# A change to a kernel

A Trainium2 kernel in Tile. Each change is traced through the code before it is run; then its result is given, and at the end why.

## The inputs

From the reference program:

~~~python
D_MODEL = 1024
BATCH = 1
SEQ = 1024
DEPTH = 1
CTX_LEN = 256
GRID_W = 64
D_CONV = 1024
CONV_W = 3
N_HEADS = 8
DK = 64
DV = 128
D_MLSTM = N_HEADS * DV
D_FF = 4 * D_MODEL
CHUNK = 128
N_DIR = 2
N_BRANCH = 2
EPS = 1e-6
STATE_SPLITS = (N_HEADS * DK, D_MLSTM, N_DIR * N_HEADS, N_DIR * N_HEADS)
REST_SPLITS = (N_HEADS * DK, D_MLSTM, D_CONV, D_CONV, D_CONV, N_BRANCH * D_MODEL)
COL_SPLITS = STATE_SPLITS + REST_SPLITS
D_IN = sum(COL_SPLITS)
N_STATE_COLS = sum(STATE_SPLITS)
COL_OFFSETS = tuple(np.cumsum(COL_SPLITS)[:-1].tolist())
STATE_OFFSETS = tuple(np.cumsum(STATE_SPLITS)[:-1].tolist())
F_GATE_OFFSET = N_HEADS * DK + D_MLSTM + N_DIR * N_HEADS
kernel_name = "hybrid_conv_mlstm_prefix_dit"
_drawn_inputs = setup_inputs
def setup_inputs(seed: int = 0) -> dict:
    key = jax.random.key(seed)
    ks = jax.random.split(key, 20)
    def nrm(k, shape, s):
        return jax.random.normal(k, shape, jnp.float32) * s
    b_in = nrm(ks[7], (DEPTH, D_IN), 0.02)
    b_in = b_in.at[:, F_GATE_OFFSET:F_GATE_OFFSET + N_DIR * N_HEADS].add(
        jnp.tile(jnp.linspace(3.0, 6.0, N_HEADS), N_DIR))
    return {
        "x": nrm(ks[0], (BATCH, SEQ, D_MODEL), 1.0),
        "c": nrm(ks[1], (BATCH, D_MODEL), 1.0),
        "ctx": nrm(ks[2], (BATCH, CTX_LEN, D_MODEL), 1.0),
        "c_ctx": nrm(ks[3], (D_MODEL,), 1.0),
        "w_mod": nrm(ks[4], (DEPTH, D_MODEL, 6 * D_MODEL), 0.5 * D_MODEL ** -0.5),
        "b_mod": nrm(ks[5], (DEPTH, 6 * D_MODEL), 0.02),
        "norm1_w": 1.0 + nrm(ks[6], (DEPTH, D_MODEL), 0.02),
        "w_in": nrm(ks[8], (DEPTH, D_MODEL, D_IN), D_MODEL ** -0.5),
        "b_in": b_in,
        "conv_w": nrm(ks[9], (DEPTH, CONV_W, D_CONV), 0.5),
        "mlstm_norm_w": 1.0 + nrm(ks[10], (DEPTH, D_MLSTM), 0.02),
        "w_conv_out": nrm(ks[11], (DEPTH, D_CONV, D_MODEL), D_CONV ** -0.5),
        "w_mlstm_out": nrm(ks[12], (DEPTH, D_MLSTM, D_MODEL), D_MLSTM ** -0.5),
        "w_out": nrm(ks[13], (DEPTH, D_MODEL, D_MODEL), D_MODEL ** -0.5),
        "norm2_w": 1.0 + nrm(ks[14], (DEPTH, D_MODEL), 0.02),
        "w_ff1": nrm(ks[15], (DEPTH, D_MODEL, D_FF), D_MODEL ** -0.5),
        "w_ff2": nrm(ks[16], (DEPTH, D_FF, D_MODEL), D_FF ** -0.5),
        "final_norm_w": 1.0 + nrm(ks[17], (D_MODEL,), 0.02),
    }
def setup_inputs(seed=0):
    import zlib
    import numpy as np
    out = dict(_drawn_inputs(seed))
    spreads = {}
    factors = {'ctx': 24.792,
     'c_ctx': 27.344,
     'norm1_w': 6.798,
     'mlstm_norm_w': 64.0,
     'norm2_w': 48.784,
     'final_norm_w': 8.045,
     'w_mlstm_out': 3.082}
    for name, (base, spread) in spreads.items():
        noise = np.random.default_rng([zlib.crc32(name.encode()), seed]).standard_normal(out[name].shape)
        drawn = base * np.exp(spread * noise) if base else spread * noise
        out[name] = __import__('jax').numpy.asarray(drawn.astype(out[name].dtype))
    for name, factor in factors.items():
        out[name] = (out[name] * factor).astype(out[name].dtype)
    return out
~~~

## The kernel

This version passes the check below. Parts that the changes do not touch are left out, as marked.

~~~python
from contextlib import ExitStack
import concourse.bass as bass
import concourse.tile as tile
from concourse import mybir
from concourse._compat import with_exitstack
F32 = mybir.dt.float32
F32R = mybir.dt.float32r
AF = mybir.ActivationFunctionType
ALU = mybir.AluOpType
PSUM = bass.MemoryType.PSUM
P = 128
D = 1024
KT = 8
T = 1024
TT = 8
NCTX = 2
H = 8
NF = 32
EPS = 1e-6
NPG = 38
NPG2 = 3
U_K, U_Q, U_O, U_X, U_GC, U_GB, U_MA, U_MB = 0, 4, 8, 16, 24, 32, 40, 48
# ... lines 23 to 29 stand in the diff
CST = {}
_off = 0
for _name, _n in (("ident", 128), ("mask", 256), ("ones", 128), ("ident2", 128), ("flip", 128), ("dsel", 128), ("t2", 64), ("e", 16), ("selh", 8), ("selht", 128), ("comb", 2)):
    if _name == "ident2":
        NCST0 = _off
    CST[_name] = (_off, _n)
    _off += _n
NCST = _off
@with_exitstack
def tile_block(ctx: ExitStack, tc: tile.TileContext, x, cx, w_mod, w_v0, w_v, w_unit, w_conv, w_mls, w_o, w_f1, w_f2, cols_d, rows_d, cst_d, out):
    nc = tc.nc
    V, A, G, PE, SY = nc.vector, nc.scalar, nc.gpsimd, nc.tensor, nc.sync
    cpool = ctx.enter_context(tc.tile_pool(name="cpool", bufs=1))
    pg = ctx.enter_context(tc.tile_pool(name="pg", bufs=NPG))
    ws = ctx.enter_context(tc.tile_pool(name="ws", bufs=2))
    uid = [0]
    def nm(s):
        uid[0] += 1
        return f"{s}_{uid[0]}"
    def page(shape, dt=F32, name="pg"):
        return pg.tile(shape, dt, tag="pg", name=nm(name))
    def half(name):
        return ws.tile([P, 512], F32, tag="half", name=nm(name), bufs=4)
    cols = cpool.tile([P, NCOL], F32, name="cols")
    cst0 = cpool.tile([P, NCST0], F32, name="cst0")
    cst1 = page([P, NCST - NCST0], name="cst1")
    def col(name, i=0, n=1):
        o = COLS[name][0] + i
        return cols[:, o : o + n]
    def C(name):
        o, n = CST[name]
        if o < NCST0:
            return cst0[:, o : o + n]
        return cst1[:, o - NCST0 : o - NCST0 + n]
    ident, flip = C("ident"), C("flip")
    mask = C("mask").rearrange("p (d t) -> p d t", d=2)
    def split(src, hi, lo, eng_hi=None, eng_lo=None):
        if eng_hi is V:
            V.tensor_copy(hi, src)
        else:
            A.activation(hi, src, AF.Copy)
        (eng_lo or G).tensor_tensor(lo, src, hi.bitcast(F32), op=ALU.subtract)
    def load_w(src, eng_lo=None, eng_hi=None):
        n = 1024
        st = ws.tile([P, n], F32, tag="wst", name=nm("wst"))
        SY.dma_start(st, src)
        hi = ws.tile([P, n], F32R, tag="whi", name=nm("whi"))
        lo = ws.tile([P, n], F32R, tag="wlo", name=nm("wlo"))
        split(st, hi, lo, eng_hi, eng_lo)
        return hi, lo
    pumps = []
    def pump(n=1):
        for _ in range(n):
            while pumps:
                try:
                    next(pumps[0])
                    break
                except StopIteration:
                    pumps.pop(0)
    def drain():
        while pumps:
            pump()
    SY.dma_start(cols, cols_d)
    ps_es = ExitStack()
    wm = ps_es.enter_context(tc.tile_pool(name="wm", bufs=2))
    psg = ps_es.enter_context(tc.tile_pool(name="psg", bufs=4, space=PSUM))
    psm = ps_es.enter_context(tc.tile_pool(name="psm", bufs=1, space=PSUM))
    def bank(tag="g"):
        if tag == "g":
            return psg.tile([P, 512], F32, tag="g", name=nm("psg"))
        return psm.tile([P, 512], F32, tag=tag, name=nm("ps" + tag), bufs=2 if tag == "m" else 1)
    sig = cpool.tile([P, 16], F32, name="sig")
    A.activation(sig, col("c2", 0, 16), AF.Sigmoid)
    sil = cpool.tile([P, 8, 2], F32, name="sil")
    V.tensor_tensor(sil, col("c2", 0, 16).rearrange("p (v k) -> p k v", v=2), sig.rearrange("p (v k) -> p k v", v=2), op=ALU.mult)
    sil4 = cpool.tile([P, 8, 4], F32R, name="sil4")
    V.tensor_copy(sil4[:, :, 0:2], sil)
    V.tensor_tensor(sil4[:, :, 2:4], sil, sil4[:, :, 0:2].bitcast(F32), op=ALU.subtract)
    eps_c = cpool.tile([P, 1], F32, name="eps_c")
    V.memset(eps_c, EPS)
    xs = {}
    def load_x(t, src):
# ... lines 112 to 152 stand in the diff
        sd = ws.tile([P, 1], F32, tag="sd", name=nm("sd"))
        A.activation(sd, ss, AF.Sqrt, bias=eps_c, scale=1.0 / D)
# ... lines 155 to 197 stand in the diff
        for k in range(KT):
            wk = [w[0][:, k * P : (k + 1) * P], w[1][:, k * P : (k + 1) * P]]
            for i, (a, b) in enumerate(PASS):
                for hf in range(2):
                    PE.matmul(o[hf], wk[a], act[b][k][:, hf * 512 : hf * 512 + 512], start=k == 0 and i == 0, stop=k == KT - 1 and i == 2)
# ... lines 203 to 208 stand in the diff
    SY.dma_start(gb, rows_d[0:1, 1024:1056].to_broadcast([P, 32]))
    kb8 = cpool.tile([P, 4], F32, name="kb8")
    V.tensor_scalar(kb8, col("unit_b", U_K, 4), 0.125, None, op0=ALU.mult)
    gz = page([P, 8, 32], name="gz")
    gzc = page([P, 2, 32], name="gzc")
    def proj_v(p):
        n = 288 if p == 0 else 256
        kper = 3 if p == 0 else 4
        wts = {}
        for i0 in range(0, KT, kper):
            kn = min(kper, KT - i0)
            if p == 0:
                st = page([P, kper, n], F32, "v0s")
                SY.dma_start(st[:, :kn, :], w_v0[:, i0 : i0 + kn, :])
                hi = page([P, kper, n], F32R, "v0h")
                lo = page([P, kper, n], F32R, "v0l")
                split(st[:, :kn, :], hi[:, :kn, :], lo[:, :kn, :], eng_lo=V)
            else:
                hi, lo = load_w(w_v[p - 1, :, i0 * 256 : (i0 + kn) * 256])
                hi = hi.rearrange("p (k n) -> p k n", n=256)
                lo = lo.rearrange("p (k n) -> p k n", n=256)
            for k in range(kn):
                wts[i0 + k] = (hi[:, k, :], lo[:, k, :])
        va = [page([P, 8, 129], name="va") for _ in range(2)]
        vc = [wm.tile([P, 2, 129], F32, tag="vc", name=nm("vc"), bufs=4) for _ in range(2)]
        for t_ in va + vc:
            G.memset(t_[:, :, 128:129], 1.0)
        for c in range(8 + 2):
            o = bank()
            for k in range(KT):
                if c < 8:
                    acts = [hT[i][k][:, c * P : (c + 1) * P] for i in range(2)]
                else:
                    cc = (k % 4) * 256 + (c - 8) * P
                    acts = [(hch, hcl)[i][k // 4][:, cc : cc + P] for i in range(2)]
                for i, (a, b) in enumerate(((0, 0), (0, 1), (1, 0))):
                    PE.matmul(o[:, :n], acts[a], wts[k][b], start=k == 0 and i == 0, stop=k == KT - 1 and i == 2)
            for hh in range(2):
                dst = va[hh][:, c, 0:128] if c < 8 else vc[hh][:, c - 8, 0:128]
                V.tensor_tensor(dst, o[:, hh * P : (hh + 1) * P], vb[:, p * 256 + hh * P : p * 256 + hh * P + P], op=ALU.add)
            if p == 0:
                dst = gz[:, c, :] if c < 8 else gzc[:, c - 8, :]
                V.tensor_tensor(dst, o[:, 256:288], gb, op=ALU.add)
# ... lines 252 to 260 stand in the diff
        o = bank()
        for k in range(KT):
            for i, (a, b) in enumerate(PASS):
                PE.matmul(o[:, :256], w[a][:, k * P : (k + 1) * P], (hch, hcl)[b][k // 4][:, cs_(k)], start=k == 0 and i == 0, stop=k == KT - 1 and i == 2)
# ... lines 265 to 273 stand in the diff
                    A.activation(
                        q2[hh][dd * 64 : dd * 64 + 64, hf * 512 : hf * 512 + 512], o[hf][hh * 64 : hh * 64 + 64, :],
                        AF.Identity, bias=col("unit_b", U_Q + p)[hh * 64 : hh * 64 + 64, :],
                    )
        return q2
    gt = {}
    for n_ in ("a", "nm", "wk", "gd"):
        gt[n_] = cpool.tile([P, 2, 8, 8], F32, name="gt_" + n_)
    wkc = cpool.tile([P, 2, 2, 8], F32, name="wkc")
    md = cpool.tile([P, 2, 8, 8], F32, name="md")
    def log_sig(f, lf, shape):
        n = shape
        t1, t2, t3 = [page([P, 512], name="ls")[: n[0], : n[1]] for _ in range(3)]
        V.tensor_scalar(t1, f, -1.0, None, op0=ALU.mult)
        V.tensor_tensor(t1, t1, f, op=ALU.min)
        A.activation(t1, t1, AF.Exp)
        V.tensor_scalar(t2, t1, 1.0, None, op0=ALU.add)
        V.tensor_scalar(t3, t2, -1.0, None, op0=ALU.add)
        V.tensor_tensor(t1, t1, t3, op=ALU.subtract)
        V.reciprocal(t3, t2)
        V.tensor_tensor(t1, t1, t3, op=ALU.mult)
        A.activation(t2, t2, AF.Ln)
        V.tensor_tensor(t1, t1, t2, op=ALU.add)
        V.scalar_tensor_tensor(lf, f, 0.0, t1, op0=ALU.min, op1=ALU.subtract)
    def gates():
        IF = cst1[:, 0:256]
        rc = {}
        for gi, n_ in ((0, "i"), (1, "f")):
            r = page([P, 2, 2, 128], name="rc" + n_)
            rc[n_] = r
            for c in range(2):
                for d in range(2):
                    o = bank("u")
                    PE.matmul(o[0:8, 0:256], gzc[:, c, gi * 16 + d * 8 : gi * 16 + d * 8 + 8], IF, start=True, stop=True)
                    V.tensor_copy(r[0:8, d, c if d == 0 else 1 - c, :], o[0:8, d * 128 : d * 128 + 128])
        ci = rc["i"].rearrange("p d c t -> p (d c t)")[0:8, :]
        cf = rc["f"].rearrange("p d c t -> p (d c t)")[0:8, :]
        lf = page([P, 512], name="lfc")[0:8, :]
        log_sig(cf, lf, (8, 512))
        zero = page([P, 256], name="zero")
        G.memset(zero, 0.0)
        pk = page([P, 2, 512], name="pk")
        bsc = pk[0:8, 0, :]
        ac = pk[0:8, 1, :]
        am = page([P, 512], name="am")[0:8, :]
        m0 = cpool.tile([P, 2], F32, name="m0")
        nmul = cpool.tile([P, 2], F32, name="nmul")
        for d in range(2):
            s_ = slice(d * 256, d * 256 + 256)
            V.tensor_tensor_scan(bsc[:, s_], lf[:, s_], zero[0:8, :], 0.0, op0=ALU.add, op1=ALU.add)
        V.tensor_tensor(ac, ci, bsc, op=ALU.subtract)
        for d in range(2):
            V.tensor_reduce(m0[0:8, d : d + 1], ac[:, d * 256 : d * 256 + 256], axis=mybir.AxisListType.X, op=ALU.max)
        V.tensor_scalar(m0[0:8, :], m0[0:8, :], 0.0, None, op0=ALU.max)
        V.tensor_scalar(nmul[0:8, :], m0[0:8, :], -1.0, None, op0=ALU.mult)
        V.tensor_tensor(m0[0:8, :], m0[0:8, :], bsc.rearrange("p (d t) -> p d t", d=2)[:, :, 255], op=ALU.add)
        for d in range(2):
            s_ = slice(d * 256, d * 256 + 256)
            A.activation(am[:, s_], ac[:, s_], AF.Exp, bias=nmul[0:8, d : d + 1])
# ... lines 333 to 358 left out
        rows = {}
        for gi, n_ in ((0, "i"), (1, "f")):
            g2 = small((2, 8, 8))
# ... lines 362 to 372 left out
        a_ = small((128,))
        V.tensor_tensor(a_, rows["i"], b_, op=ALU.subtract)
        at = small((128,))
# ... lines 376 to 396 left out
        V.tensor_reduce(mpr, sel, axis=mybir.AxisListType.X, op=ALU.add)
# ... lines 398 to 400 left out
        mu = small((128,))
        V.tensor_scalar(mu, at, mpr, None, op0=ALU.max)
        V.tensor_scalar(q4[:, 1], mu, -1.0, None, op0=ALU.mult)
        A.activation(q4[:, 2], a_, AF.Exp, bias=q4[:, 1, 127:128])
        V.tensor_tensor(b_, b_, mu, op=ALU.add)
        A.activation(q4[:, 3], b_, AF.Exp, scale=-1.0)
        dec = small((1,))
        A.activation(dec, mpr, AF.Exp, bias=q4[:, 1, 127:128])
# ... lines 409 to 411 left out
        tmp = small((4, 64))
# ... lines 413 to 430 left out
    for t_ in wqz:
        G.memset(t_, 0.0)
    def mlstm(p, va, vc, kT, kcT, q2):
# ... lines 434 to 436 left out
        for c in range(2):
            kt_ = bank("u")
            PE.transpose(kt_[:, 0:128], kcT[:, c * P : (c + 1) * P], ident)
            kw = wm.tile([P, 2, 2, 64], F32, tag="kw", name=nm("kw"))
# ... lines 441 to 444 left out
        for hh in range(2):
            for c in range(2):
                PE.matmul(uo[:, hh * 129 : hh * 129 + 129], kwc[c][:, hh].rearrange("p d k -> p (d k)"), vc[hh][:, c, :], start=c == 0, stop=c == 1)
        for hh in range(2):
# ... lines 449 to 452 left out
        for c in range(8):
            kt_ = bank("u")
            PE.transpose(kt_[:, 0:128], kT[:, c * P : (c + 1) * P], ident)
            kw = wm.tile([P, 2, 2, 64], F32, tag="kw", name=nm("kw"))
# ... lines 457 to 474 left out
        for c in range(8):
            for hh in range(2):
# ... lines 477 to 484 left out
                mv = mt[:, 128:384].rearrange("p (d t) -> p d t", d=2)
# ... lines 486 to 512 left out
                A.activation(n0, hs[hh][:, c, :], AF.Square, accum_out=ssq[hh][:, c : c + 1])
                yield
        for hh in range(2):
            h = 2 * p + hh
            A.activation(ssq[hh], ssq[hh], AF.Sqrt, bias=eps_c, scale=1.0 / 128)
            V.reciprocal(ssq[hh], ssq[hh])
            hT_ = hs[hh].rearrange("p c v -> p (c v)")
            for c0 in range(0, 8, 4):
                b = bank("u")
                for c in range(c0, c0 + 4):
                    A.activation(hs[hh][:, c, :], hs[hh][:, c, :], AF.Copy, scale=ssq[hh][:, c : c + 1])
                    PE.transpose(b[:, (c - c0) * P : (c - c0 + 1) * P], hs[hh][:, c, :], ident)
                A.activation(hT_[:, c0 * P : c0 * P + 512], b, AF.Copy, scale=col("mn", h))
                if c0:
# ... lines 527 to 537 stand in the diff
            f(o[hf], slice(hf * 512, hf * 512 + 512))
    Bh, Bl = [], []
    def o_unit(h):
        w = load_w(w_unit[U_O + h])
        o = gemm_unit(w, hT)
        while hsT[h] is None:
            pump(1)
        hi, lo = page([P, T], F32R, "Bh"), page([P, T], F32R, "Bl")
        def f(b, s):
            sg = half("sg")
            A.activation(sg, b, AF.Sigmoid, bias=col("unit_b", U_O + h))
            V.tensor_tensor(sg, sg, hsT[h][:, s], op=ALU.mult)
            split(sg, hi[:, s], lo[:, s], eng_lo=V)
        evac2(o, f)
        Bh.append(hi)
        Bl.append(lo)
    for h in range(H):
        o_unit(h)
    drain()
    B = (Bh, Bl)
    ps_es.close()
    psg = ctx.enter_context(tc.tile_pool(name="psg2", bufs=8, space=PSUM))
    pg2 = ctx.enter_context(tc.tile_pool(name="pg2", bufs=NPG2))
# ... lines 561 to 574 stand in the diff
        gated(w_mls, U_MB, B, n, lambda b, sg, s: V.tensor_tensor(t[:, s], b, sg, op=ALU.mult))
        t2.append(t)
    Ah, Al, Af = [], [], []
    def split_a():
        hi, lo = page([P, T], F32R, "Ah"), page([P, T], F32R, "Al")
        split(Af.pop(0), hi, lo)
        Ah.append(hi)
        Al.append(lo)
    for j in range(KT):
        w = load_w(w_unit[U_X + j])
        o = gemm_unit(w, hT)
# ... lines 586 to 592 stand in the diff
        av = a.rearrange("p (r t) -> p r t", t=64)
        uv = xin.rearrange("p (r t) -> p r t", t=64)
# ... lines 595 to 607 stand in the diff
            G.tensor_tensor(t2[n][:, s], t2[n][:, s], sg, op=ALU.add)
        gated(w_conv, U_MA, (Ah, Al), n, f)
    Mh, Ml = [], []
    for n in range(KT):
        hi, lo = page([P, T], F32R, "Mh"), page([P, T], F32R, "Ml")
# ... lines 613 to 679 stand in the diff
        for k in range(KT):
# ... lines 681 to 729 stand in the diff
        k, n = w.shape
        return np.ascontiguousarray(w.reshape(KT, P, n // P, P).transpose(2, 1, 0, 3).reshape(n // P, P, KT * P))
    def colv(v):
        return v.reshape(-1, P).T
    w_in, b_in = i["w_in"][0], i["b_in"][0]
    o = {}
    o["x"] = i["x"][0]
    o["cx"] = i["ctx"][0]
    o["w_mod"] = i["w_mod"][0]
    wv = w_in[:, 512:1536]
    v0 = np.concatenate([wv[:, 0:256], w_in[:, 1536:1568]], axis=1)
    o["w_v0"] = v0.reshape(KT, P, 288).transpose(1, 0, 2)
    o["w_v"] = wv[:, 256:].reshape(KT, P, 3, 256).transpose(2, 1, 0, 3).reshape(3, P, KT * 256)
    reg = [(0, 512), (1568, 512), (2080, 1024), (3104, 1024), (4128, 1024), (5152, 1024), (6176, 2048)]
    o["w_unit"] = units(np.concatenate([w_in[:, s : s + n] for s, n in reg], axis=1))
    o["w_conv"] = units(i["w_conv_out"][0])
    o["w_mls"] = units(i["w_mlstm_out"][0])
    o["w_o"] = i["w_out"][0].reshape(4, 2, P, 2, 512).transpose(3, 0, 2, 1, 4).reshape(2, 4, P, 1024)
    o["w_f1"] = units(i["w_ff1"][0])
    o["w_f2"] = i["w_ff2"][0]
    bm = i["b_mod"][0].reshape(6, D)
    parts = {
# ... lines 752 to 762 stand in the diff
    j_ = np.where(d_ == 0, c_, 7 - c_)
    s, t = r[:, None], r[None, :]
    selht = np.zeros((P, P))
    selht[:8] = (h_[None, :] == np.arange(8)[:, None])
    comb = np.zeros((P, 2))
    comb[[0, 2], 0] = 1
    comb[[1, 3], 1] = 1
    cst = {
        "ident": eye, "ident2": eye, "flip": eye[::-1], "dsel": (d_[:, None] == d_[None, :]) * 1.0,
        "t2": (r[:, None] % 64 == np.arange(64)[None, :]) * 1.0,
        "e": (d_[:, None] * 8 + j_[:, None] == np.arange(16)[None, :]) * 1.0,
        "selh": (h_[:, None] == np.arange(8)[None, :]) * 1.0,
        "mask": np.concatenate([np.where(s <= t, 0.0, -3e38), np.where(s >= t, 0.0, -3e38)], axis=1),
        "selht": selht, "comb": comb, "ones": np.ones((P, P)),
# ... lines 777 to 779 left out
def kernel(**inputs):
# ... lines 781 to 787 left out
    for name, a in _layout({k: _np.asarray(v) for k, v in inputs.items()}).items():
        arrays[f"in_{name}_dram"] = a
        args.append(nc.dram_tensor(f"in_{name}_dram", a.shape, _mybir.dt.from_np(a.dtype), kind="ExternalInput").ap())
    args.append(nc.dram_tensor("out_0_dram", (T, D), F32, kind="ExternalOutput").ap())
# ... lines 792 to 795 left out
~~~

## The check

Each version is built for the chip and then run in the instruction-level simulator with its race detector on. The run must end, and the outputs must be finite and agree with the reference within bounds. A version can fail by a data race, a semaphore race, a deadlock, NaN or inf, wrong values, a read of memory that it has not written, or a refusal by the build. The simulator fills memory that was never written with NaN and refuses most reads of bytes that still belong to an earlier tile. Tile gives a tile its slot at its first write; tiles of one tag take their slots in the order in which the code first writes them, while other ready work may be reordered; a deadlock over slots is found when the kernel is built.

## Change 1, to the kernel above

~~~diff
--- before.py
+++ after.py
@@ -23,7 +23,7 @@
 NUNIT = 56
 COLS = {}
 _off = 0
-for _name, _n in (("unit_b", NUNIT), ("n1", 8), ("n2", 8), ("mn", 8), ("cw", 24), ("bmod", 32), ("c2", 16)):
+for _name, _n in (("unit_b", NUNIT), ("n1", 8), ("n2", 8), ("mn", 8), ("cw", 24), ("bmod", 48), ("c2", 16)):
     COLS[_name] = (_off, _n)
     _off += _n
 NCOL = _off
@@ -112,41 +112,22 @@
         xt = page([P, D], name="x")
         SY.dma_start(xt, src)
         return xt
+    def wide(st, eng_hi=None, eng_lo=None):
+        hi, lo = page([P, 1024], F32R, "whi"), page([P, 1024], F32R, "wlo")
+        split(st, hi, lo, eng_hi, eng_lo)
+        return hi, lo
+    def load_wide(src, **kw):
+        st = page([P, 1024], name="wst")
+        SY.dma_start(st, src)
+        return wide(st, **kw)
+    def load_wide_s(src, **kw):
+        st = ws.tile([P, 1024], F32, tag="wst", name=nm("wst"))
+        SY.dma_start(st, src)
+        return wide(st, **kw)
     for t in range(4):
         xs[t] = load_x(t, x[t * P : (t + 1) * P, :])
     SY.dma_start(cst0, cst_d[:, :NCST0])
-    SY.dma_start(cst1, cst_d[:, NCST0:])
-    mrow = [bank() for _ in range(4)]
-    for k in range(KT):
-        for s in range(2):
-            hi, lo = load_w(w_mod[k * P : (k + 1) * P, s * D : (s + 1) * D], eng_lo=V)
-            for hf in range(2):
-                o = mrow[2 * s + hf][0:4, :]
-                PE.matmul(o, sil4[:, k, :], hi[:, hf * 512 : hf * 512 + 512], start=k == 0, stop=False)
-                PE.matmul(o, sil4[:, k, :], lo[:, hf * 512 : hf * 512 + 512], start=False, stop=k == KT - 1)
-    mrow_sb = page([P, 1024], name="mrow")
-    mrow_sb2 = page([P, 1024], name="mrow2")
-    for i in range(4):
-        dst = (mrow_sb, mrow_sb2)[i // 2][0:4, (i % 2) * 512 : (i % 2) * 512 + 512]
-        if i % 2:
-            A.copy(dst, mrow[i][0:4, :])
-        else:
-            V.tensor_copy(dst, mrow[i][0:4, :])
-    mcol = bank("u")
-    for i in range(16):
-        PE.matmul(mcol[:, 2 * i : 2 * i + 2], (mrow_sb, mrow_sb2)[i // 8][0:4, (i % 8) * P : (i % 8 + 1) * P], C("comb")[0:4, :], start=True, stop=True)
-    mc = mcol[:, 0:32].rearrange("p (i v) -> p v i", v=2)
-    shv = cpool.tile([P, 2, 8], F32, name="shv")
-    scv = cpool.tile([P, 2, 8], F32, name="scv")
-    for v in range(2):
-        V.tensor_tensor(shv[:, v, :], mc[:, v, 0:8], col("bmod", 0, 8), op=ALU.add)
-        V.tensor_tensor(scv[:, v, :], mc[:, v, 8:16], col("bmod", 8, 8), op=ALU.add)
-        V.scalar_tensor_tensor(scv[:, v, :], scv[:, v, :], 1.0, col("n1", 0, 8), op0=ALU.add, op1=ALU.mult)
-    for t in range(4, 8):
-        xs[t] = load_x(t, x[t * P : (t + 1) * P, :])
-    for t in range(NCTX):
-        xs[8 + t] = load_x(8 + t, cx[t * P : (t + 1) * P, :])
-    def rstd_of(xt, tag):
+    def rstd_of(xt):
         ss = ws.tile([P, 1], F32, tag="ss", name=nm("ss"))
         junk = page([P, D], name="junk")
         A.activation(junk, xt, AF.Square, accum_out=ss)
@@ -155,43 +136,63 @@
         rs = ws.tile([P, 1], F32, tag="rs", name=nm("rs"))
         V.reciprocal(rs, sd)
         return rs
-    def norm_rows(groups, nt, h32, gname):
-        for gi, tiles in groups:
-            hats = []
-            for t in tiles:
-                rs = rstd_of(xs[t], gname)
-                V.tensor_scalar(xs[t], xs[t], rs, None, op0=ALU.mult)
-                hats.append(xs[t])
-            for k in range(KT):
-                b = bank()
-                for j, xh in enumerate(hats):
-                    PE.transpose(b[:, j * P : (j + 1) * P], xh[:, k * P : (k + 1) * P], ident)
-                n = len(hats) * P
-                yield gi, k, b[:, :n]
-    hh_, hl_ = [], []
+    xT = [page([P, T], name="xT") for _ in range(KT)]
+    cT = [page([P, 4, 256], name="cT") for _ in range(2)]
+    def rows_to_features(tiles, dst):
+        for t in tiles:
+            rs = rstd_of(xs[t])
+            V.tensor_scalar(xs[t], xs[t], rs, None, op0=ALU.mult)
+        for k in range(KT):
+            b = bank()
+            for j, t in enumerate(tiles):
+                PE.transpose(b[:, j * P : (j + 1) * P], xs[t][:, k * P : (k + 1) * P], ident)
+            A.copy(dst(k), b[:, : len(tiles) * P])
+    mcol = bank("u")
+    mc = mcol[:, 0:64].rearrange("p (i v) -> p i v", v=4)
+    V.memset(mcol[:, 0:64], 0.0)
+    n = 0
     for k in range(KT):
-        hh_.append(page([P, T], F32R, "hh"))
-        hl_.append(page([P, T], F32R, "hl"))
-    def modulate_split(b, hi, lo, s, sh, n, i):
-        tmp = half("mtmp")
-        if i % 2:
-            A.activation(tmp[:, :n], b, AF.Identity, scale=s, bias=sh)
-        else:
-            V.tensor_scalar(tmp[:, :n], b, s, sh, op0=ALU.mult, op1=ALU.add)
-        if i % 2:
-            V.tensor_copy(hi, tmp[:, :n])
-        else:
-            A.activation(hi, tmp[:, :n], AF.Copy)
-        (G if i % 2 else V).tensor_tensor(lo, tmp[:, :n], hi.bitcast(F32), op=ALU.subtract)
-    for gi, k, b in norm_rows([(0, range(0, 4)), (1, range(4, 8))], 512, None, "x"):
-        sl = slice(gi * 512, gi * 512 + 512)
-        modulate_split(b, hh_[k][:, sl], hl_[k][:, sl], scv[:, 0, k : k + 1], shv[:, 0, k : k + 1], 512, k)
+        for s in range(2):
+            hi, lo = load_wide(w_mod[k * P : (k + 1) * P, s * D : (s + 1) * D], eng_lo=G if n % 3 == 2 else V)
+            for i in range(KT):
+                for w_ in (hi, lo):
+                    PE.matmul(mc[:, s * 8 + i, :], w_[:, i * P : (i + 1) * P], sil4[:, k, :], start=n == 0 and i == 0 and w_ is hi, stop=k == KT - 1 and w_ is lo)
+            n += 1
+        if k == 2:
+            rows_to_features(range(0, 4), lambda k: xT[k][:, 0:512])
+    wk0 = load_wide(w_unit[U_K], eng_lo=V)
+    wq0 = load_wide(w_unit[U_Q])
+    for t in range(4, 8):
+        xs[t] = load_x(t, x[t * P : (t + 1) * P, :])
+    for t in range(NCTX):
+        xs[8 + t] = load_x(8 + t, cx[t * P : (t + 1) * P, :])
+    SY.dma_start(cst1, cst_d[:, NCST0:])
+    mcs = half("mcs")[:, 0:64].rearrange("p (i v) -> p i v", v=4)
+    V.tensor_copy(mcs, mc)
+    mod1 = cpool.tile([P, 2, 2, 8], F32, name="mod1")
+    mv = mcs.rearrange("p (s k) v -> p v s k", s=2)
+    V.tensor_tensor(mod1, mv[:, 0:2], mv[:, 2:4], op=ALU.add)
+    for v in range(2):
+        V.tensor_tensor(mod1[:, v].rearrange("p s k -> p (s k)"), mod1[:, v].rearrange("p s k -> p (s k)"), col("bmod", 0, 16), op=ALU.add)
+        V.scalar_tensor_tensor(mod1[:, v, 1], mod1[:, v, 1], 1.0, col("n1", 0, 8), op0=ALU.add, op1=ALU.mult)
+    hh_ = [page([P, T], F32R, "hh") for _ in range(KT)]
+    hl_ = [page([P, T], F32R, "hl") for _ in range(KT)]
+    def modulate_split(src, hi, lo, sh, sc, i, keep=None):
+        n = src.free_size()
+        tmp = keep if keep is not None else half("mtmp")[:, :n]
+        V.tensor_scalar(tmp, src, sc, sh, op0=ALU.mult, op1=ALU.add)
+        if hi is not None:
+            A.activation(hi, tmp, AF.Copy)
+            (G if i % 2 else V).tensor_tensor(lo, tmp, hi.bitcast(F32), op=ALU.subtract)
+    def mod_half(g):
+        sl = slice(g * 512, g * 512 + 512)
+        for k in range(KT):
+            modulate_split(xT[k][:, sl], hh_[k][:, sl], hl_[k][:, sl], mod1[:, 0, 0, k : k + 1], mod1[:, 0, 1, k : k + 1], k)
+    mod_half(0)
     hch = [page([P, 1024], F32R, "hch") for _ in range(2)]
     hcl = [page([P, 1024], F32R, "hcl") for _ in range(2)]
     def cs_(k):
         return slice((k % 4) * 256, (k % 4) * 256 + 256)
-    for gi, k, b in norm_rows([(0, range(8, 10))], 256, None, "c"):
-        modulate_split(b, hch[k // 4][:, cs_(k)], hcl[k // 4][:, cs_(k)], scv[:, 1, k : k + 1], shv[:, 1, k : k + 1], 256, k)
     PASS = ((0, 0), (0, 1), (1, 0))
     def gemm_unit(w, act, banks=None, pumpn=1):
         o = [bank(), bank()]
@@ -203,6 +204,19 @@
             pump(pumpn)
         return o
     hT = (hh_, hl_)
+    def gemm_half(w, act, hf, o):
+        for k in range(KT):
+            for i, (a, b) in enumerate(PASS):
+                for w_, o_ in zip(w, o):
+                    PE.matmul(o_, w_[a][:, k * P : (k + 1) * P], act[b][k][:, hf * 512 : hf * 512 + 512], start=k == 0 and i == 0, stop=k == KT - 1 and i == 2)
+    kq0 = [[bank(), bank()], [bank(), bank()]]
+    gemm_half((wk0, wq0), hT, 0, kq0[0])
+    rows_to_features(range(4, 8), lambda k: xT[k][:, 512:1024])
+    mod_half(1)
+    gemm_half((wk0, wq0), hT, 1, kq0[1])
+    rows_to_features(range(8, 10), lambda k: cT[k // 4][:, k % 4, :])
+    for k in range(KT):
+        modulate_split(cT[k // 4][:, k % 4, :], hch[k // 4][:, cs_(k)], hcl[k // 4][:, cs_(k)], mod1[:, 1, 0, k : k + 1], mod1[:, 1, 1, k : k + 1], k)
     vb = page([P, 1024], name="vb")
     SY.dma_start(vb, rows_d[0:1, 0:1024].to_broadcast([P, 1024]))
     gb = wm.tile([P, 32], F32, name="gb", bufs=1)
@@ -252,9 +266,9 @@
             pump(1)
         return va, vc
     def proj_k(p):
-        w = load_w(w_unit[U_K + p])
+        w = load_w(w_unit[U_K + p]) if p else wk0
         kT = page([P, T], name="kT")
-        o = gemm_unit(w, hT)
+        o = gemm_unit(w, hT) if p else [kq0[0][0], kq0[1][0]]
         for hf in range(2):
             A.activation(kT[:, hf * 512 : hf * 512 + 512], o[hf], AF.Identity, bias=kb8[:, p : p + 1], scale=0.125)
         kcT = wm.tile([P, 256], F32, tag="kcT", name=nm("kcT"))
@@ -265,9 +279,8 @@
         A.activation(kcT, o[:, :256], AF.Identity, bias=kb8[:, p : p + 1], scale=0.125)
         return kT, kcT
     def proj_q(p):
-        w = load_w(w_unit[U_Q + p])
         q2 = [page([P, T], name="q2") for _ in range(2)]
-        o = gemm_unit(w, hT)
+        o = gemm_unit(load_w(w_unit[U_Q + p]), hT) if p else [kq0[0][1], kq0[1][1]]
         for hf in range(2):
             for hh in range(2):
                 for dd in range(2):
@@ -527,11 +540,15 @@
                     hsT[h] = hT_
                 yield
     for p in range(4):
-        va, vc = proj_v(p)
-        if p == 0:
+        if p:
+            va, vc = proj_v(p)
+            kT, kcT = proj_k(p)
+            q2 = proj_q(p)
+        else:
+            kT, kcT = proj_k(p)
+            q2 = proj_q(p)
+            va, vc = proj_v(p)
             pumps.append(gates())
-        kT, kcT = proj_k(p)
-        q2 = proj_q(p)
         pumps.append(mlstm(p, va, vc, kT, kcT, q2))
     def evac2(o, f):
         for hf in range(2):
@@ -561,14 +578,40 @@
     def page2(shape, dt=F32, name="pg2"):
         return pg2.tile(shape, dt, tag="pg2", name=nm(name))
     def gated(w_proj, mu, act, n, f):
-        w = load_w(w_proj[n])
-        oy = gemm_unit(w, act)
-        w = load_w(w_unit[mu + n])
-        om = gemm_unit(w, hT)
+        om = gemm_unit(load_w(w_unit[mu + n]), hT, pumpn=0)
+        sg = [half("sg") for _ in range(2)]
         for hf in range(2):
-            sg = half("sg")
-            A.activation(sg, om[hf], AF.Sigmoid, bias=col("unit_b", mu + n))
-            f(oy[hf], sg, slice(hf * 512, hf * 512 + 512))
+            A.activation(sg[hf], om[hf], AF.Sigmoid, bias=col("unit_b", mu + n))
+        oy = gemm_unit(load_w(w_proj[n]), act, pumpn=0)
+        for hf in range(2):
+            f(oy[hf], sg[hf], slice(hf * 512, hf * 512 + 512))
+        pump(2)
+    m2 = cpool.tile([P, 4, 8], F32, name="m2")
+    def mod_rest():
+        for s in range(4):
+            acc = page([P, D], name="macc")
+            for k in range(KT):
+                st = pg2.tile([P, D], F32, tag="mst", name=nm("mst"), bufs=1)
+                SY.dma_start(st, w_mod[k * P : (k + 1) * P, (s + 2) * D : (s + 3) * D])
+                if k == 0:
+                    V.tensor_scalar(acc, st, sil[:, k, 0:1], None, op0=ALU.mult)
+                else:
+                    V.scalar_tensor_tensor(acc, st, sil[:, k, 0:1], acc, op0=ALU.mult, op1=ALU.add)
+                yield
+            b = bank()
+            for k in range(KT):
+                PE.matmul(b[:, 2 * k : 2 * k + 2], acc[:, k * P : (k + 1) * P], C("ones")[:, 0:2], start=True, stop=True)
+            V.tensor_tensor(m2[:, s], b[:, 0:16].rearrange("p (k v) -> p k v", v=2)[:, :, 0], col("bmod", 16 + 8 * s, 8), op=ALU.add)
+        V.scalar_tensor_tensor(m2[:, 2], m2[:, 2], 1.0, col("n2", 0, 8), op0=ALU.add, op1=ALU.mult)
+    def grow(s):
+        g = page([P, D], name="grow")
+        for hf in range(2):
+            b = bank()
+            for k in range(4):
+                PE.transpose(b[:, k * P : (k + 1) * P], m2[:, s, 4 * hf + k : 4 * hf + k + 1].to_broadcast([P, P]), ident)
+            A.copy(g[:, hf * 512 : hf * 512 + 512], b)
+        return g
+    pumps.append(mod_rest())
     t2 = []
     for n in range(KT):
         t = page2([P, T], name="t2") if n < NPG2 else page([P, T], name="t2")
@@ -586,7 +629,8 @@
         xin = page([P, T], name="xin")
         evac2(o, lambda b, s: A.activation(xin[:, s], b, AF.Identity, bias=col("unit_b", U_X + j)))
         w = load_w(w_unit[U_GC + j])
-        o = gemm_unit(w, hT)
+        o = gemm_unit(w, hT, pumpn=0)
+        pump(3)
         evac2(o, lambda b, s: V.scalar_tensor_tensor(xin[:, s], b, col("unit_b", U_GC + j), xin[:, s], op0=ALU.add, op1=ALU.mult))
         a = page([P, T], name="cva")
         V.tensor_scalar(a, xin, col("cw", 8 + j), None, op0=ALU.mult)
@@ -595,13 +639,14 @@
         V.scalar_tensor_tensor(av[:, :, 1:64], uv[:, :, 0:63], col("cw", j), av[:, :, 1:64], op0=ALU.mult, op1=ALU.add)
         V.scalar_tensor_tensor(av[:, :, 0:63], uv[:, :, 1:64], col("cw", 16 + j), av[:, :, 0:63], op0=ALU.mult, op1=ALU.add)
         w = load_w(w_unit[U_GB + j])
-        o = gemm_unit(w, hT)
+        o = gemm_unit(w, hT, pumpn=0)
         evac2(o, lambda b, s: V.scalar_tensor_tensor(a[:, s], b, col("unit_b", U_GB + j), a[:, s], op0=ALU.add, op1=ALU.mult))
         Af.append(a)
         if j < 4:
             split_a()
     while Af:
         split_a()
+    drain()
     for n in range(KT):
         def f(b, sg, s):
             V.tensor_tensor(sg, b, sg, op=ALU.mult)
@@ -613,67 +658,35 @@
         split(t2[n], hi, lo, eng_lo=V if n % 2 else G)
         Mh.append(hi)
         Ml.append(lo)
-    def mod_section(s):
-        acc = page([P, D], name="macc")
-        for k in range(KT):
-            st = ws.tile([P, D], F32, tag="wst", name=nm("mst"))
-            SY.dma_start(st, w_mod[k * P : (k + 1) * P, s * D : (s + 1) * D])
-            if k == 0:
-                V.tensor_scalar(acc, st, sil[:, k, 0:1], None, op0=ALU.mult)
-            else:
-                V.scalar_tensor_tensor(acc, st, sil[:, k, 0:1], acc, op0=ALU.mult, op1=ALU.add)
-        return acc
-    def mod_row(s, ri):
-        acc = mod_section(s)
-        g = page([P, D], name="grow")
-        SY.dma_start(g, rows_d[0:1, ri : ri + D].to_broadcast([P, D]))
+    g1 = grow(0)
+    x1 = [None] * TT
+    h2f = [page([P, 2, 512], name="h2f") for _ in range(4)]
+    h2h = [page([P, T], F32R, "h2h") for _ in range(KT)]
+    h2l = [page([P, T], F32R, "h2l") for _ in range(KT)]
+    h2 = (h2h, h2l)
+    for tg in range(2):
+        for t in range(4 * tg, 4 * tg + 4):
+            x1[t] = page2([P, D], name="x1") if t < NPG2 else page([P, D], name="x1")
+            SY.dma_start(x1[t], x[t * P : (t + 1) * P, :])
         for hf in range(2):
             s_ = slice(hf * 512, hf * 512 + 512)
-            b = bank()
-            PE.matmul(b, C("ones"), acc[:, s_], start=True, stop=True)
-            V.tensor_tensor(g[:, s_], b, g[:, s_], op=ALU.add)
-        return g
-    def mod_cols(s, ci, dst):
-        acc = mod_section(s)
-        b = bank()
-        for k in range(KT):
-            PE.matmul(b[:, 2 * k : 2 * k + 2], acc[:, k * P : (k + 1) * P], C("ones")[:, 0:2], start=True, stop=True)
-        V.tensor_tensor(dst, b[:, 0:16].rearrange("p (k v) -> p k v", v=2)[:, :, 0], col("bmod", ci, 8), op=ALU.add)
-    g1 = mod_row(2, 1056)
-    sh2 = cpool.tile([P, 8], F32, name="sh2")
-    sc2 = cpool.tile([P, 8], F32, name="sc2")
-    mod_cols(3, 16, sh2)
-    mod_cols(4, 24, sc2)
-    V.scalar_tensor_tensor(sc2, sc2, 1.0, col("n2", 0, 8), op0=ALU.add, op1=ALU.mult)
-    x1 = []
-    for t in range(TT):
-        xt = page2([P, D], name="x1") if t < NPG2 else page([P, D], name="x1")
-        SY.dma_start(xt, x[t * P : (t + 1) * P, :])
-        x1.append(xt)
-    for hf in range(2):
-        s_ = slice(hf * 512, hf * 512 + 512)
-        wt = []
-        for q in range(4):
-            st = ws.tile([P, 1024], F32, tag="wst", name=nm("wst"))
-            SY.dma_start(st, w_o[hf, q])
-            hi, lo = page([P, 1024], F32R, "woh"), page([P, 1024], F32R, "wol")
-            split(st, hi, lo)
-            wt.append((hi, lo))
-        for t in range(TT):
-            b = bank()
-            for k in range(KT):
-                ks = slice((k % 2) * 512, (k % 2) * 512 + 512)
-                for i, (a_, w_) in enumerate(PASS):
-                    PE.matmul(b, (Mh, Ml)[a_][k][:, t * P : (t + 1) * P], wt[k // 2][w_][:, ks], start=k == 0 and i == 0, stop=k == KT - 1 and i == 2)
-            tmp = half("otmp")
-            V.tensor_tensor(tmp, b, g1[:, s_], op=ALU.mult)
-            G.tensor_tensor(x1[t][:, s_], x1[t][:, s_], tmp, op=ALU.add)
-    h2h = [page([P, T], F32R, "h2h") for _ in range(KT)]
-    h2l = [page([P, T], F32R, "h2l") for _ in range(KT)]
-    for g in range(2):
+            bs = [bank() for _ in range(4)]
+            for q in range(4):
+                w = load_w(w_o[hf, q])
+                for kk in range(2):
+                    k = 2 * q + kk
+                    for j, b in enumerate(bs):
+                        t = 4 * tg + j
+                        for i, (a_, w_) in enumerate(PASS):
+                            PE.matmul(b, (Mh, Ml)[a_][k][:, t * P : (t + 1) * P], w[w_][:, kk * 512 : kk * 512 + 512], start=k == 0 and i == 0, stop=k == KT - 1 and i == 2)
+            for j, b in enumerate(bs):
+                t = 4 * tg + j
+                tmp = half("otmp")
+                V.tensor_tensor(tmp, b, g1[:, s_], op=ALU.mult)
+                (G if j % 2 else V).tensor_tensor(x1[t][:, s_], x1[t][:, s_], tmp, op=ALU.add)
         hats = []
-        for t in range(4 * g, 4 * g + 4):
-            rs = rstd_of(x1[t], "n2")
+        for t in range(4 * tg, 4 * tg + 4):
+            rs = rstd_of(x1[t])
             xh = page([P, D], name="xh")
             V.tensor_scalar(xh, x1[t], rs, None, op0=ALU.mult)
             hats.append(xh)
@@ -681,49 +694,68 @@
             b = bank()
             for j, xh in enumerate(hats):
                 PE.transpose(b[:, j * P : (j + 1) * P], xh[:, k * P : (k + 1) * P], ident)
-            s_ = slice(g * 512, g * 512 + 512)
-            modulate_split(b, h2h[k][:, s_], h2l[k][:, s_], sc2[:, k : k + 1], sh2[:, k : k + 1], 512, k)
-    h2 = (h2h, h2l)
-    g2 = mod_row(5, 1056 + 1024)
+            sl = slice(tg * 512, tg * 512 + 512)
+            if tg == 0:
+                modulate_split(b, None, None, m2[:, 1, k : k + 1], m2[:, 2, k : k + 1], k, keep=h2f[k // 2][:, k % 2, :])
+            else:
+                modulate_split(b, h2h[k][:, sl], h2l[k][:, sl], m2[:, 1, k : k + 1], m2[:, 2, k : k + 1], k)
+        if tg == 0:
+            w1_0 = [load_wide(w_f1[f]) for f in range(4)]
+    for k in range(KT):
+        split(h2f[k // 2][:, k % 2, :], h2h[k][:, 0:512], h2l[k][:, 0:512], eng_lo=G if k % 2 else V)
+    g2 = grow(3)
     NB = 4
+    fw = None
     for blk in range(NF // NB):
-        fh, fl, w2 = [], [], []
-        for f in range(NB):
-            w = load_w(w_f1[blk * NB + f])
-            o = gemm_unit(w, h2)
-            hi, lo = page([P, T], F32R, "fh"), page([P, T], F32R, "fl")
-            def f2(b, s):
-                r = half("relu")
-                A.activation(r, b, AF.Relu)
-                A.activation(r, r, AF.Square)
-                split(r, hi[:, s], lo[:, s], eng_hi=V)
-            evac2(o, f2)
-            fh.append(hi)
-            fl.append(lo)
-        for f in range(NB):
-            st = ws.tile([P, 1024], F32, tag="wst", name=nm("wst"))
-            fi = blk * NB + f
-            SY.dma_start(st, w_f2[fi * P : (fi + 1) * P, :])
-            hi, lo = page([P, 1024], F32R, "w2h"), page([P, 1024], F32R, "w2l")
-            split(st, hi, lo)
-            w2.append((hi, lo))
-        for t in range(TT):
-            o = [bank(), bank()]
+        fh = [page([P, T], F32R, "fh") for _ in range(NB)]
+        fl = [page([P, T], F32R, "fl") for _ in range(NB)]
+        w2 = []
+        def relu2(f, b, hf):
+            s = slice(hf * 512, hf * 512 + 512)
+            r = half("relu")
+            A.activation(r, b, AF.Relu)
+            A.activation(r, r, AF.Square)
+            split(r, fh[f][:, s], fl[f][:, s], eng_hi=V, eng_lo=V)
+        def load_w2(f):
+            w2.append(load_wide_s(w_f2[(blk * NB + f) * P : (blk * NB + f + 1) * P, :]))
+        if blk == 0:
+            for hf in range(2):
+                o = [bank() for _ in range(NB)]
+                gemm_half(w1_0, h2, hf, o)
+                for f in range(NB):
+                    relu2(f, o[f], hf)
             for f in range(NB):
-                for i, (a_, w_) in enumerate(PASS):
-                    for hf in range(2):
-                        PE.matmul(o[hf], (fh, fl)[a_][f][:, t * P : (t + 1) * P], w2[f][w_][:, hf * 512 : hf * 512 + 512], start=f == 0 and i == 0, stop=f == NB - 1 and i == 2)
-            def f3(b, s):
-                tmp = half("ftmp")
-                V.tensor_tensor(tmp, b, g2[:, s], op=ALU.mult)
-                G.tensor_tensor(x1[t][:, s], x1[t][:, s], tmp, op=ALU.add)
-            evac2(o, f3)
-    fw = page([P, D], name="fw")
-    SY.dma_start(fw, rows_d[0:1, 1056 + 2048 : 1056 + 3072].to_broadcast([P, D]))
-    for t in range(TT):
-        rs = rstd_of(x1[t], "n3")
-        V.scalar_tensor_tensor(x1[t], x1[t], rs, fw, op0=ALU.mult, op1=ALU.mult)
-        SY.dma_start(out[t * P : (t + 1) * P, :], x1[t])
+                load_w2(f)
+        else:
+            for f in range(NB):
+                o = gemm_unit(load_w(w_f1[blk * NB + f]), h2)
+                for hf in range(2):
+                    relu2(f, o[hf], hf)
+                load_w2(f)
+        for tp in range(TT // 2):
+            o = [[bank(), bank()] for _ in range(2)]
+            for fs in (range(NB - 1), range(NB - 1, NB)):
+                for j in range(2):
+                    t = 2 * tp + j
+                    for f in fs:
+                        for i, (a_, w_) in enumerate(PASS):
+                            for hf in range(2):
+                                PE.matmul(o[j][hf], (fh, fl)[a_][f][:, t * P : (t + 1) * P], w2[f][w_][:, hf * 512 : hf * 512 + 512], start=f == 0 and i == 0, stop=f == NB - 1 and i == 2)
+            last = blk == NF // NB - 1
+            for j in range(2):
+                t = 2 * tp + j
+                for hf in range(2):
+                    s = slice(hf * 512, hf * 512 + 512)
+                    tmp = half("ftmp")
+                    V.tensor_tensor(tmp, o[j][hf], g2[:, s], op=ALU.mult)
+                    (V if last else G).tensor_tensor(x1[t][:, s], x1[t][:, s], tmp, op=ALU.add)
+                if last:
+                    if fw is None:
+                        fw = page([P, D], name="fw")
+                        SY.dma_start(fw, rows_d[0:1, 1056:2080].to_broadcast([P, D]))
+                    rs = rstd_of(x1[t])
+                    V.scalar_tensor_tensor(x1[t], x1[t], rs, fw, op0=ALU.mult, op1=ALU.mult)
+                    SY.dma_start(out[t * P : (t + 1) * P, :], x1[t])
 def _layout(i):
     import numpy as np
     def units(w):
@@ -752,11 +784,11 @@
         "unit_b": colv(np.concatenate([b_in[s : s + n] for s, n in reg])),
         "n1": colv(i["norm1_w"][0]), "n2": colv(i["norm2_w"][0]), "mn": colv(i["mlstm_norm_w"][0]),
         "cw": colv(i["conv_w"][0].reshape(-1)),
-        "bmod": colv(bm[[0, 1, 3, 4]].reshape(-1)),
+        "bmod": colv(bm.reshape(-1)),
         "c2": np.concatenate([colv(i["c"][0]), colv(i["c_ctx"])], axis=1),
     }
     o["cols"] = np.concatenate([parts[n] for n in COLS], axis=1)
-    o["rows"] = np.concatenate([b_in[512:1568], bm[2], bm[5], i["final_norm_w"]])[None, :]
+    o["rows"] = np.concatenate([b_in[512:1568], i["final_norm_w"]])[None, :]
     r = np.arange(P)
     eye = np.eye(P)
     d_, c_, h_ = r // 64, (r // 8) % 8, r % 8
~~~

### Trace

1. Hunks in order.
 - `COLS`: "bmod" grows from 32 to 48 columns.
 - `wide`, `load_wide`, `load_wide_s` put split weights in "pg" pages; the `mrow` section goes.
 - `rows_to_features`, `xT`, `cT`: transposes through "g" banks into pages. `mcol` becomes a direct accumulator in the "u" bank; `mod1` replaces `shv`/`scv`.
 - `gemm_half` and `kq0`: four "g" banks for the k and q units of p = 0, computed early.
 - `proj_k`, `proj_q`: p = 0 reads `kq0`. The p loop puts `proj_v(0)` last.
 - `gated` reordered; `mod_rest` pumped, `mst` in pg2; `grow` builds rows by transpose.
 - The w_o phase goes in two groups of four tiles; the feed-forward gets `w1_0`, `relu2`, and paired output tiles.
 - `_layout`: full `bm` in columns, shorter "rows".

2. `mcol` accumulation. Sixteen 4-column groups share one bank and stay open over k = 0..7. Do their starts clear each other? `start=n == 0 and i == 0 and w_ is hi` is true once, at k = 0, s = 0, i = 0. That matmul clears the bits of the bank; i = 1..7 and, at n = 1, columns 32..63 then find clear bits and overwrite, and later ones add. That is the idiom which the Trainium skill's PSUM page allows for groups on disjoint columns. The memset beforehand is only a Vector write of zeros, ordered by the tile dependency. Closed.

3. `mod1` shapes. `mc` is [P, 16, 4], with columns c, c_ctx and their low parts from `sil4`. `mv` becomes (v, s, k), and `mv[:, 0:2] + mv[:, 2:4]` adds high and low parts into [P, 2, 2, 8]. Shift is index 0, scale index 1, and `col("bmod", 0, 16)` holds sections 0 and 1 in that order. The offsets 16 + 8s in `mod_rest` match sections 2..5 of the full `bm`. Values agree.

4. Pages at `mod_half(0)`, against NPG = 38. Tiles 0..3 of `xs` are released after their transposes. Live: xs4..9 (6), `xT` 8, `wk0`/`wq0` 4, `cst1` 1, `hh_`/`hl_` 16, which is 35, and one `junk` page makes 36. It fits.

5. "g" banks, with `psg` at `bufs=4`. Question: does any stretch need a fifth? Trace first writes in code order.
 - `rows_to_features(range(0, 4), ...)` at k == 2: each `b` is released by its `A.copy`; nothing else holds "g". Fine.
 - `gemm_half((wk0, wq0), hT, 0, kq0[0])`: first writes of `kq0[0][0]` and `kq0[0][1]`. Two slots held.
 - `rows_to_features(range(4, 8), ...)`: eight banks rotate over the other two slots, each freed by its `A.copy` into `xT`, whose pages already have slots. Fine.
 - `gemm_half((wk0, wq0), hT, 1, kq0[1])`: first writes of `kq0[1][0]` and `kq0[1][1]`. Four slots held, none free.
 - `rows_to_features(range(8, 10), lambda k: cT[k // 4][:, k % 4, :])`: at k = 0, `b = bank()` with `PE.transpose(b[:, ...])` needs a fifth "g" slot.

6. What can free one of the four? Readers of `kq0` are only in `proj_k(0)`, `A.activation(kT[:, ...], o[hf], ...)` on `[kq0[0][0], kq0[1][0]]`, and in `proj_q(0)`, the activations into `q2` from `[kq0[0][1], kq0[1][1]]`. Both stand later in the code. A slot returns only after all of its tile's accessors have run.

7. Could those activations be scheduled ahead of the stuck transposes, since ready work may be reordered? Their inputs are ready: `kq0` is complete and `kb8` needs only `cols`. Their outputs, however, are new tiles: `kT` and `q2` are `page(...)`, tag "pg". Tiles of one tag get their first writes in code order. Before `kT` stands the first write of `cT[0]`, the `A.copy(dst(k), b[...])` of the k = 0 trip, also tag "pg". That copy reads the very `b` which has no slot. `hch`, `hcl` and `vb` also come before `kT` in the tag, and the first two depend on `cT`.

8. So the cycle is: transpose into `b` waits for a `kq0` bank; the bank waits for the activation into `kT` or `q2`; that write waits, by tag order, for the first write of `cT[0]`; that write waits for the transpose. No Vector or PE order is needed for it, and free "pg" slots do not help, because only the order of the tag counts. Could the transpose's bank be taken before `kq0[1]`? "g" also goes in code order, and `kq0[1]` is written first. Could `bank()` there draw from "u" or "m"? The default is `tag="g"`. The cycle stays.

9. The earlier code held two "g" banks per `gemm_unit` and evacuated them at once, so the count of four was enough there; the new overlap is what exhausts it.

10. Remaining places, briefly. `gated` holds `sg` in two of four "half" slots across `gemm_unit(..., pumpn=0)`, and `f` allocates no half tile in the lines shown. `pump(2)` runs `mod_rest` with `bank()` resolving to the reassigned 8-bank `psg`. `drain()` precedes `grow(0)` and all uses of `m2`, so `m2` is written before it is read. The w_o phase uses four banks per half out of 8. `C("ones")` lies before "ident2", so in `cst0`. The final rows slice 1056:2080 matches the shortened "rows". The SBUF total cannot be formed, since some tiles are allocated in lines left out; `mst` adds one 4 KiB buffer.

11. Pages in the w_o phase: `Mh`/`Ml` 16, x1[3..7] 5, `g1` 1, `h2f` 4, `w1_0` 8, at most `cst1` 1, which is 35 before `Mh`/`Ml` are released; then `xh` and `h2h`/`h2l` follow. No second cycle appears there.

12. Weighing. The slot cycle of steps 5 to 8 does not depend on timing and comes before anything executes, since slots are settled at build. Nothing else found would fail earlier. The forecast is a deadlock over the four "g" banks, reported while the kernel is built.

Verdict before the run: it deadlocks (chance of passing: 7 in 100).

### Result

The version deadlocked.

~~~text
DeadlockException: Deadlock detected!
Tile vc_422_2320 (needed by I-2324, InstMemset from kernel.py::249) is waiting for a slot of tag 'vc' of pool 'wm' (bufs=4); all of that tag's slots are held by vc_209_994, vc_210_995, vc_229_1294, vc_230_1295.
Tile whi_296_1769 (needed by I-1771, InstActivation from kernel.py::70) is waiting for a slot of tag 'whi' of pool 'ws' (bufs=2); all of that tag's slots are held by whi_222_1282, whi_225_1288.
Tile wst_414_2306 (needed by I-2307, InstDMACopy from kernel.py::75) is waiting for a slot of tag 'wst' of pool 'ws' (bufs=2); all of that tag's slots are held by wst_295_1767, wst_345_2010.
Tile psg_174_852 (needed by I-853, InstMatmult from kernel.py::148) is waiting for a slot of tag 'g' of pool 'psg' (bufs=4); all of that tag's slots are held by psg_130_624, psg_131_625, psg_132_626, psg_133_627.
If the tiles on a line above must be live at the same time, raise bufs= for their tag or give some of them another tag.
  line 824, in kernel: with _tile.TileContext(nc) as tc:
~~~

## Trying a fix

Steps 5 to 8 found it: psg_174_852, wanted by I-853, is step 5's fifth bank, and psg_130_624 to psg_133_627 are `kq0`. The vc, whi and wst lines are its backlog. The context transposes must precede `kq0[1]`; two banks then remain for them.

~~~diff
--- before.py
+++ after.py
@@ -214,6 +214,6 @@
     rows_to_features(range(4, 8), lambda k: xT[k][:, 512:1024])
     mod_half(1)
+    rows_to_features(range(8, 10), lambda k: cT[k // 4][:, k % 4, :])
     gemm_half((wk0, wq0), hT, 1, kq0[1])
-    rows_to_features(range(8, 10), lambda k: cT[k // 4][:, k % 4, :])
     for k in range(KT):
         modulate_split(cT[k // 4][:, k % 4, :], hch[k // 4][:, cs_(k)], hcl[k // 4][:, cs_(k)], mod1[:, 1, 0, k : k + 1], mod1[:, 1, 1, k : k + 1], k)
~~~

The context transposes now rotate through two free banks into `cT`, and `kq0[1]` takes them afterwards. The next `bank()`, in `proj_k(0)`, follows the `kT` activations, which free two. Page demand does not grow. The remaining risk is hidden: `gates` now starts 16 pumps later against the p loop's pages, partly in left-out lines, and several later phases reach exactly 38 pages. A pass is likelier than not. Chance of passing: 72 in 100.

The patched version stopped with an error in the simulator.

~~~text
RuntimeError: I-503: start=False matmul into psu_16_105 outside an open accumulation group in that PSUM bank (none started, already stopped, or the data belongs to another group): missing start=True?
~~~

### A second try, on top of the first

The build now ends, so the slot fault is gone and one that it hid shows; step 2 checked the starts but not the stops. psu_16_105 is `mcol`, `bank("u")` with its own tile number 105. Counting on, each trip makes 22 numbers and `rows_to_features` 80, so trip n = 14 (k = 7, s = 0) has its first matmuls at I-501 and I-502. `stop=k == KT - 1 and w_ is lo` is true at I-502, for i = 0, and closes the group that the bank's single start opened. I-503, i = 1 with `hi`, then adds with `start=False` and is refused. One start needs one stop, on the last matmul into the bank: n = 15, i = 7, `lo`. More starts would clear the bits of sums still open. No other printed bank has this slip.

~~~diff
--- before.py
+++ after.py
@@ -157,5 +157,5 @@
             for i in range(KT):
                 for w_ in (hi, lo):
-                    PE.matmul(mc[:, s * 8 + i, :], w_[:, i * P : (i + 1) * P], sil4[:, k, :], start=n == 0 and i == 0 and w_ is hi, stop=k == KT - 1 and w_ is lo)
+                    PE.matmul(mc[:, s * 8 + i, :], w_[:, i * P : (i + 1) * P], sil4[:, k, :], start=n == 0 and i == 0 and w_ is hi, stop=n == 2 * KT - 1 and i == KT - 1 and w_ is lo)
             n += 1
         if k == 2:
~~~

All 256 matmuls into `mcol` now lie between one start and one stop, and `mcs` is copied after the stop. The earlier trips ran without complaint under that one start, other columns included, so the rule should hold for the rest. The risk is untested later phases whose values have not yet been compared. The build itself already succeeded. Chance of passing: 77 in 100.

The patched version passed the check.

The run confirms both edits together; the patched version was not run on a chip. Swapping two lines cures the deadlock and changes the code order: the second `gemm_half` now follows the context transposes. The `stop` edit only quiets the check: the Trainium skill's PSUM page finds no effect of the last-matmul flag. "must precede `kq0[1]`" is too strong: evacuating `kq0[0]` first would also free two banks.

## Why change 1 failed

The deciding rule is the check's: tiles of one tag are first written in code order, so an evacuation into a new tile cannot overtake a blocked first write of the same tag. Before the change, `mrow` and each transpose bank were copied out before the context transposes, so no result waited in "g" there. The second rule is the simulator's: in its group check, on matmuls like these over all 128 partitions, a stop closes the bank's group, and `start=False` needs an open one. Each old `mcol` matmul had its own start and stop.

On a chip. The build stops while the instructions are being ordered, so no program exists and nothing reaches a chip.

The trace in hindsight. The forecast of a deadlock was right for the first fault; steps 5 to 8 decided it and hold.

Step 2 closed too early. It checked the starts of `mcol` and never its stops, and the next run refused the first matmul after an early stop.

Step 9 says too much. Before the change `mrow` held all four "g" banks over its loop, so two banks evacuated at once was not the general pattern.

Step 11's list is short and its order is partly wrong. `load_wide` also stages each `w_f1` block in a "pg" page, and the first group's four `xh` pages are written before `w1_0`, while `Mh` and `Ml` are still needed by the second group.

Step 7's link through `kT` is inferred, since the message does not list `kT`; the deadlock bears out that reordering freed no bank. The patched version's pass agrees with the outcome of steps 3, 4, 10 and 11, though it tests none of their counts alone, and step 10 says that some allocations stand in lines left out.

To carry over. When results are left in PSUM banks to be evacuated later, count the tag's slots at each later `bank()` before the evacuation. Then check whether the evacuation's own output tile must wait, by code order within its tag, for a write that needs the missing bank. Where several sums share one start in a bank, check the stop as well: in the simulator's check it closes the group, so it belongs on the last matmul under that start.
